# A change to a kernel

A Trainium2 kernel in Tile. Each change is traced through the code before it is run; then its result is given, and at the end why.

## The inputs

From the reference program:

~~~python
D_MODEL = 1024
BATCH = 1
SEQ = 2048
DEPTH = 2
HGRN_HEADS = 4
HGRN_KEY = 128
HGRN_VAL = 128
HGRN_KW = HGRN_HEADS * HGRN_KEY
HGRN_VW = HGRN_HEADS * HGRN_VAL
HGRN_CHUNK = 64
POOL_WINDOWS = (2, 4, 8, 16)
POOL_GROUP = 128
POOL_WIDTH = POOL_GROUP * len(POOL_WINDOWS)
FOX_HEADS = 16
FOX_HEAD_DIM = 64
FOX_WIDTH = FOX_HEADS * FOX_HEAD_DIM
FOX_BLOCK = 128
EVEN_IN = 2 * HGRN_KW + 2 * HGRN_VW + 2 * POOL_WIDTH
EVEN_MIX = HGRN_VW + POOL_WIDTH
ODD_IN = 4 * FOX_WIDTH + FOX_HEADS
N_EVEN = (DEPTH + 1) // 2
N_ODD = DEPTH // 2
EPS = 1e-6
kernel_name = 'hybrid_hgrn2_pool_fox_adaln'
_drawn_inputs = setup_inputs
def setup_inputs(seed: int = 0) -> dict:
    key = jax.random.key(seed)
    ks = jax.random.split(key, 16)
    nrm = jax.random.normal
    f32 = jnp.float32
    return {
        'x': nrm(ks[0], (BATCH, SEQ, D_MODEL), f32),
        'c': nrm(ks[1], (BATCH, D_MODEL), f32),
        'norm_g': 1.0 + 0.05 * nrm(ks[2], (DEPTH, D_MODEL), f32),
        'ada_w': 0.5 * D_MODEL ** -0.5 * nrm(ks[3], (DEPTH, D_MODEL, 3 * D_MODEL), f32),
        'ada_b': 0.02 * nrm(ks[4], (DEPTH, 3 * D_MODEL), f32),
        'hgrn_lb': 0.1 * nrm(ks[5], (DEPTH + 1, HGRN_KW), f32),
        'even_w_in': D_MODEL ** -0.5 * nrm(ks[6], (N_EVEN, D_MODEL, EVEN_IN), f32),
        'hgrn_onorm_g': 1.0 + 0.05 * nrm(ks[7], (N_EVEN, HGRN_VW), f32),
        'pool_w': POOL_GROUP ** -0.5 * nrm(ks[8], (N_EVEN, len(POOL_WINDOWS), POOL_GROUP, POOL_GROUP), f32),
        'pool_scale': 1.0 + 0.05 * nrm(ks[9], (N_EVEN, POOL_WIDTH), f32),
        'even_w_out': EVEN_MIX ** -0.5 * nrm(ks[10], (N_EVEN, EVEN_MIX, D_MODEL), f32),
        'odd_w_in': D_MODEL ** -0.5 * nrm(ks[11], (N_ODD, D_MODEL, ODD_IN), f32),
        'fox_b_f': jax.random.uniform(ks[12], (N_ODD, FOX_HEADS), f32, 1.0, 4.0),
        'fox_qnorm_g': 1.0 + 0.05 * nrm(ks[13], (N_ODD, FOX_HEAD_DIM), f32),
        'fox_knorm_g': 1.0 + 0.05 * nrm(ks[14], (N_ODD, FOX_HEAD_DIM), f32),
        'odd_w_out': FOX_WIDTH ** -0.5 * nrm(ks[15], (N_ODD, FOX_WIDTH, D_MODEL), f32),
    }
def setup_inputs(seed=0):
    import zlib
    import numpy as np
    out = dict(_drawn_inputs(seed))
    spreads = {}
    factors = {'norm_g': 2.843,
     'ada_b': 3.086,
     'hgrn_lb': 7.319,
     'hgrn_onorm_g': 7.71,
     'pool_scale': 8.0,
     'fox_qnorm_g': 8.0,
     'fox_knorm_g': 8.0}
    for name, (base, spread) in spreads.items():
        noise = np.random.default_rng([zlib.crc32(name.encode()), seed]).standard_normal(out[name].shape)
        drawn = base * np.exp(spread * noise) if base else spread * noise
        out[name] = __import__('jax').numpy.asarray(drawn.astype(out[name].dtype))
    for name, factor in factors.items():
        out[name] = (out[name] * factor).astype(out[name].dtype)
    return out
~~~

## The kernel

This version passes the check below. Parts that the changes do not touch are left out, as marked.

~~~python
from contextlib import ExitStack
import concourse.bass as bass
import concourse.tile as tile
from concourse import mybir
from concourse.masks import make_identity
from concourse._compat import with_exitstack
F32 = mybir.dt.float32
F32R = mybir.dt.float32r
BF16 = mybir.dt.bfloat16
U8 = mybir.dt.uint8
AF = mybir.ActivationFunctionType
ALU = mybir.AluOpType
AX = mybir.AxisListType
PSUM = bass.MemoryType.PSUM
DRAM = bass.MemoryType.DRAM
P = 128
T = 2048
D = 1024
ND = D // P
SEG = 512
NSEG = T // SEG
NTB = SEG // P
NH = 16
HD = 64
EPS = 1e-6
NEG = -1e30
@with_exitstack
def trunk(ctx, tc, x, cvec, norm_g, ada_w, ada_b, ada_bg, lbp, w0, w0o, w1, w1f, w1o,
          onorm, poolw, pscale, foxb, qkg, out):
    nc = tc.nc
    V, S, G = nc.vector, nc.scalar, nc.gpsimd
    mm = nc.tensor.matmul
    E = ctx.enter_context
    cp = E(tc.tile_pool(name="cp", bufs=1))
    big = E(tc.tile_pool(name="big", bufs=2))
    wp = E(tc.tile_pool(name="wp", bufs=2))
    xp = E(tc.tile_pool(name="xp", bufs=5))
    qp = E(tc.tile_pool(name="qp", bufs=3))
    kp = E(tc.tile_pool(name="kp", bufs=3))
    tp = E(tc.tile_pool(name="tp", bufs=7))
    sp = E(tc.tile_pool(name="sp", bufs=2))
    ps = E(tc.tile_pool(name="ps", bufs=2, space=PSUM))
    dr = E(tc.tile_pool(name="dr", bufs=1, space=DRAM))
    S.preload_act_table_set("natural_log_exp_and_others")
    def small(shape, name, dt=F32):
        return sp.tile(shape, dt, name=name, tag=name)
    def tmp(name, dt=F32, shape=(P, 512)):
        return tp.tile(list(shape), dt, name=name, tag="tmp")
    def ps_misc(name):
        return ps.tile([P, 512], F32, name=name, tag="misc", bufs=1)
    def ps_pj(name):
        return ps.tile([P, 512], F32, name=name, tag="pj", bufs=2)
    def ps_st(name):
        return ps.tile([P, 512], F32, name=name, tag="st", bufs=2)
    def ps_o(name):
        return ps.tile([P, 512], F32, name=name, tag="o", bufs=1)
    def ps_mx(name):
        return ps.tile([P, 512], F32, name=name, tag="mx", bufs=2)
    def f(ap):
        return ap.bitcast(F32)
    ident = cp.tile([P, P], F32, name="ident")
    make_identity(nc, ident)
    identb = cp.tile([P, P], BF16, name="identb")
    make_identity(nc, identb)
    mq = cp.tile([P, P], BF16, name="mq")
    G.memset(mq, 0.0)
    G.affine_select(out=mq, in_=mq, pattern=[[-1, P]], compare_op=ALU.is_ge, fill=NEG,
                    base=0, channel_multiplier=1)
    mk = cp.tile([P, P], BF16, name="mk")
    G.memset(mk, 0.0)
    G.affine_select(out=mk, in_=mk, pattern=[[1, P]], compare_op=ALU.is_ge, fill=NEG,
                    base=0, channel_multiplier=-1)
    ones = cp.tile([P, P], F32, name="ones")
    V.memset(ones, 1.0 / P)
    one1 = cp.tile([P, 1], F32, name="one1")
    V.memset(one1, 1.0)
    zero1 = cp.tile([P, 1], F32, name="zero1")
    V.memset(zero1, 0.0)
    eps1 = cp.tile([P, 1], F32, name="eps1")
    V.memset(eps1, EPS)
    sel = cp.tile([P, 2, P], F32R, name="sel")
    self32 = tmp("self32", F32, (P, 2, P))
    V.memset(self32, 0.0)
    V.memset(self32[:, 0, 0:HD], 1.0)
    V.memset(self32[:, 1, HD:P], 1.0)
    V.tensor_copy(sel, self32)
    NL = 7
    lmask = cp.tile([P, NL, SEG // 2], U8, name="lmask")
    for lv in range(NL):
        half = 1 << lv
        b = 2 * half
        mf = tmp("lmf")[:, 0:SEG // 2].rearrange("p (c n h) -> p c n h", n=P // b, h=half)
        G.memset(mf, 1.0)
        G.affine_select(out=mf, in_=mf, pattern=[[0, NTB], [-b, P // b], [0, half]],
                        compare_op=ALU.is_ge, fill=0.0, base=0, channel_multiplier=1)
        G.affine_select(out=mf, in_=mf, pattern=[[0, NTB], [b, P // b], [0, half]],
                        compare_op=ALU.is_ge, fill=0.0, base=half - 1, channel_multiplier=-1)
        V.tensor_copy(lmask[:, lv, :].rearrange("p (c n h) -> p c n h", n=P // b, h=half), mf)
    invc = cp.tile([P, 4, 16], F32, name="invc")
    io = tmp("io", mybir.dt.int32)[:, 0:16]
    G.iota(io, pattern=[[1, 16]], base=1, channel_multiplier=0)
# ... lines 102 to 107 left out
    for name, ap in (("cv", cvec), ("ng", norm_g), ("adab", ada_b), ("lbp", lbp), ("onorm", onorm),
                     ("pscale", pscale), ("qkg", qkg)):
        t = cp.tile(list(ap.shape), F32, name="c_" + name)
        nc.sync.dma_start(t, ap)
        col[name] = t
    fb = cp.tile([NH, 1], F32, name="fb")
    nc.sync.dma_start(fb, foxb)
    V.tensor_scalar(col["qkg"][0:HD], col["qkg"][0:HD], HD ** -0.5, None, op0=ALU.mult)
    x1d = dr.tile([T, D], F32, name="x1d")
    k1d = dr.tile([NH, P, T], F32, name="k1d")
    k2d = dr.tile([NH, HD + 4, T], F32, name="k2d")
    vd = dr.tile([NH, P, T // P, P], F32, name="vd")
    cfd = dr.tile([NH, 4, T], F32, name="cfd")
    q4d = dr.tile([4, SEG], F32, name="q4d")
    gd = dr.tile([2, D], F32, name="gd")
# ... lines 123 to 137 left out
        S.activation(r0, r0, AF.Exp, scale=-0.5)
        t = small(sh, "t_" + name)
        V.tensor_tensor(t, r0, r0, op=ALU.mult)
        V.tensor_tensor(t, t, ms, op=ALU.mult)
        V.tensor_scalar(t, t, -0.5, 1.5, op0=ALU.mult, op1=ALU.add)
        V.tensor_tensor(out_t, t, r0, op=ALU.mult)
    def silu_from(out_t, src, t):
        S.activation(t, src, AF.Exp, scale=-1.0)
        S.activation(t, t, AF.Ln, bias=1.0)
        S.activation(t, t, AF.Exp, scale=-1.0)
        V.tensor_tensor(out_t, src, t, op=ALU.mult)
    def split_lo(out_t, full, hi, eng=None):
        (eng or V).tensor_tensor(out_t, full, f(hi), op=ALU.subtract)
    class Steps:
        def __init__(self):
            self.q, self.n = [], 0
        def add(self, gen, n):
            self.q.append(gen)
            self.n += n
        def step(self):
            while self.q:
                try:
                    next(self.q[0])
                    self.n = max(0, self.n - 1)
                    return True
                except StopIteration:
                    self.q.pop(0)
            self.n = 0
            return False
        def drain(self):
            while self.step():
                pass
    def run(gen):
        for _ in gen:
            pass
    def weave(main, nm, fill):
        nf, done = fill.n, 0
        for i, _ in enumerate(main):
            want = min(nf, nf * (i + 1) // nm)
            while done < want and fill.step():
                done += 1
        fill.drain()
    NPRO = 3
# ... lines 181 to 193 left out
    def prep_w(n):
        if n >= len(wseq) or n in wready:
            return
        src = wsrc[wseq[n][0]][wseq[n][1]]
        wt = wp.tile([P, 2, ND, 256], F32R, name="wt", tag="wt")
        for h in range(4):
            sl = slice(2 * h, 2 * h + 2)
            raw = wp.tile([P, 2, 256], F32, name="raw", tag="raw", bufs=2)
            nc.sync.dma_start(raw, src[:, sl, :])
            S.copy(wt[:, 0, sl, :], raw)
            split_lo(wt[:, 1, sl, :], raw, wt[:, 0, sl, :])
        wready[n] = wt
    def next_w(key):
        n = wpos[0]
        assert wseq[n] == key, (wseq[n], key)
        prep_w(n)
        prep_w(n + 1)
        wpos[0] += 1
        return wready.pop(n)
    PASSES = ((0, 0), (0, 1), (1, 0))
    def proj_T(pt, wt, fo, act):
        n = 0
        for d in range(ND):
            for a, b in PASSES:
                mm(pt, wt[:, a, d, fo:fo + P], act[:, d, b, :], start=(n == 0), stop=(n == 3 * ND - 1))
                n += 1
            if d == ND // 2 - 1:
                yield
    def proj_N(pt, wt, act, tb):
        n = 0
        for d in range(ND):
            for a, b in PASSES:
                mm(pt, act[:, d, b, tb * P:(tb + 1) * P], wt[:, a, d, :], start=(n == 0),
                   stop=(n == 3 * ND - 1))
                n += 1
    cond = cp.tile([P, ND], F32, name="cond")
    ct = small([P, ND], "ct")
    silu_from(cond, col["cv"], ct)
    modA = [cp.tile([P, ND], F32, name=f"modA{l}") for l in range(2)]
    modB = [cp.tile([P, ND], F32, name=f"modB{l}") for l in range(2)]
    def ada_cols(l, scratch):
        sc = f(scratch).rearrange("p a b c -> p (a b c)")
        acc = sc[:, 0:2 * D]
        for d in range(ND):
            aw = sc[:, (1 + d % 3) * 2 * D:(2 + d % 3) * 2 * D]
            nc.sync.dma_start(aw, ada_w[l, :, d, 0:2 * D])
            for h in range(2):
                sl = slice(h * D, (h + 1) * D)
                if d == 0:
                    V.tensor_scalar(acc[:, sl], aw[:, sl], cond[:, 0:1], None, op0=ALU.mult)
                else:
                    V.scalar_tensor_tensor(acc[:, sl], aw[:, sl], cond[:, d:d + 1], acc[:, sl],
                                           op0=ALU.mult, op1=ALU.add)
        ada_fin(l, acc)
    def ada_fin(l, acc):
        pm = ps_misc("pm")
        for b in range(16):
            mm(pm[:, b:b + 1], acc[:, b * P:(b + 1) * P], one1, start=True, stop=True)
        V.tensor_tensor(modB[l], pm[:, 0:8], col["adab"][:, l, 0:8], op=ALU.add)
        V.tensor_tensor(modA[l], pm[:, 8:16], col["adab"][:, l, 8:16], op=ALU.add)
        V.scalar_tensor_tensor(modA[l], modA[l], 1.0, col["ng"][:, l, :], op0=ALU.add, op1=ALU.mult)
    def ada_pool(l, c0):
        acc = xp.tile([P, D], F32, name="aacc", tag="xs")
        for d in range(ND):
            aw = xp.tile([P, D], F32, name="aw", tag="xs")
# ... lines 259 to 266 left out
    def ada_gate(l):
        for acc in ada_pool(l, 2 * D):
            yield
        row = xp.tile([1, D], F32, name="grow", tag="xs")
        brow = xp.tile([1, D], F32, name="brow", tag="xs")
        nc.sync.dma_start(brow, ada_bg[l:l + 1, :])
        for c in range(2):
            sl = slice(c * 512, (c + 1) * 512)
            pg = ps_misc("pg")
            mm(pg[0:1, :], one1, acc[:, sl], start=True, stop=True)
            V.tensor_tensor(row[:, sl], pg[0:1, :], brow[:, sl], op=ALU.add)
        nc.sync.dma_start(gd[l:l + 1, :], row)
        yield
    def ada_cols_slow(l):
        for half in range(2):
            for acc in ada_pool(l, half * D):
                yield
            pm = ps_misc("pm1")
            for b in range(8):
                mm(pm[:, b:b + 1], acc[:, b * P:(b + 1) * P], one1, start=True, stop=True)
            dst = modA[l] if half else modB[l]
            V.tensor_tensor(dst, pm[:, 0:8], col["adab"][:, l, half * 8:half * 8 + 8], op=ALU.add)
            yield
        V.scalar_tensor_tensor(modA[l], modA[l], 1.0, col["ng"][:, l, :], op0=ALU.add, op1=ALU.mult)
    def norm_T(l, xt, tb, act):
        ss = small([P, 1], "ss")
        junk = tmp("junk", BF16, (P, D))
        S.activation(junk, xt, AF.Square, accum_out=ss)
        rs = small([P, 1], "rs")
        rsqrt_mean(rs, ss, D, "x")
        xr = xp.tile([P, D], F32, name="xr", tag="xs")
        V.tensor_scalar(xr, xt, rs, None, op0=ALU.mult)
        hf = xp.tile([P, ND, P], F32, name="hf", tag="xs")
        for half in range(2):
            pt = ps_mx("ptr")
            for q in range(4):
                d = 4 * half + q
                nc.tensor.transpose(pt[:, q * P:(q + 1) * P], xr[:, d * P:(d + 1) * P], ident)
            for q in range(4):
                d = 4 * half + q
                S.activation(hf[:, d, :], pt[:, q * P:(q + 1) * P], AF.Identity,
                             scale=modA[l][:, d:d + 1], bias=modB[l][:, d:d + 1])
        hi = act[:, :, 0, tb * P:(tb + 1) * P]
        V.tensor_copy(hi, hf)
        split_lo(act[:, :, 1, tb * P:(tb + 1) * P], hf, hi)
    lb = cp.tile([P, 4], F32, name="lb")
    oml = cp.tile([P, 4], F32, name="oml")
    lm = small([P, 4], "lm")
    V.tensor_reduce(lm, col["lbp"], axis=AX.X, op=ALU.max)
    le = small([P, 4, 3], "le")
    V.tensor_tensor(le, col["lbp"], lm.unsqueeze(2).to_broadcast([P, 4, 3]), op=ALU.subtract)
    S.activation(le, le, AF.Exp)
    V.tensor_reduce(lm, le, axis=AX.X, op=ALU.add)
# ... lines 320 to 322 left out
    st0 = cp.tile([P, 4, P], F32, name="st0")
    V.memset(st0, 0.0)
    ucar = cp.tile([P, 4, 16], F32, name="ucar")
    V.memset(ucar, 0.0)
    def ch(ap):
        return ap.rearrange("p (c t) -> p c t", t=P)
    def hgrn_qf(s, h):
        L = seg0[s]
        wt, act = next_w(("a", QF[h])), L["act"]
        pq = ps_pj("pq")
        yield from proj_T(pq, wt, 0, act)
        qT = qp.tile([P, SEG], F32, name="qT", tag="qa")
        S.copy(qT, pq)
        yield
        pf = ps_pj("pf")
        yield from proj_T(pf, wt, P, act)
        e1, e2 = tmp("e1"), tmp("e2")
        S.activation(e1, pf, AF.Exp, scale=-1.0)
        S.activation(e2, pf, AF.Exp)
        S.activation(e1, e1, AF.Ln, bias=1.0)
        S.activation(e2, e2, AF.Ln, bias=1.0)
        S.activation(e1, e1, AF.Exp, scale=-1.0)
        kT = qp.tile([P, SEG], F32, name="kT", tag="qb")
        S.activation(kT, e2, AF.Exp, scale=-1.0)
        V.tensor_scalar(kT, kT, oml[:, h:h + 1], None, op0=ALU.mult)
        S.activation(e1, e1, AF.Ln, scale=oml[:, h:h + 1], bias=lb[:, h:h + 1])
        cT = kp.tile([P, SEG], F32, name="cT", tag="k1c")
        for c in range(NTB):
            V.tensor_tensor_scan(cT[:, c * P:(c + 1) * P], e1[:, c * P:(c + 1) * P],
                                 zero1.to_broadcast([P, P]), 0.0, op0=ALU.add, op1=ALU.add)
        L["qkc", h] = (qT, kT, cT)
        yield
    def hgrn_v(s, hp):
        L = seg0[s]
        wt, act = next_w(("a", II[hp])), L["act"]
        vn = kp.tile([P, NTB, 256], F32, name="vn", tag="vc")
        for t2 in range(NTB // 2):
            pv = ps_pj("pv")
            for j in range(2):
                proj_N(pv[:, j * 256:(j + 1) * 256], wt, act, 2 * t2 + j)
                yield
            S.copy(vn[:, 2 * t2:2 * t2 + 2, :], pv.rearrange("p (t c) -> p t c", c=256))
        L["v", hp] = vn
    def gates(L, key, name, wkey):
        wt, act = next_w(wkey), L["act"]
        sgs = []
        for j in range(2):
            pg = ps_pj("pgt")
            yield from proj_T(pg, wt, j * P, act)
            sg = qp.tile([P, SEG], F32, name=name, tag="sg", bufs=4)
            silu_from(sg, pg, tmp("sgt"))
            sgs.append(sg)
            yield
        L[key] = sgs
    def hgrn_core(s, h):
        L = seg0[s]
        qT, kT, cT = L["qkc", h]
        vn, hv, sg = L["v", h // 2], (h % 2) * P, L["ga", h // 2][h % 2]
        mix = L["mix"]
        pd = ps_mx("pd")
        for c in range(NTB):
            mm(pd[:, c * P:(c + 1) * P], kT[:, c * P:(c + 1) * P], qT[:, c * P:(c + 1) * P], start=True, stop=True)
        A = tmp("A")
        V.tensor_tensor(ch(A), ch(pd), ident.unsqueeze(1).to_broadcast([P, NTB, P]), op=ALU.mult)
        yield
        for lv in range(NL):
            half = 1 << lv
            b = 2 * half
            nb = SEG // b
            Dt = tmp("Dt")
            c4 = cT.rearrange("p (n two h) -> p n two h", two=2, h=half)
            d4 = Dt.rearrange("p (n two h) -> p n two h", two=2, h=half)
            mid = c4[:, :, 0, half - 1:half].to_broadcast([P, nb, half])
            V.tensor_tensor(d4[:, :, 1, :], c4[:, :, 1, :], mid, op=ALU.subtract)
            V.tensor_tensor(d4[:, :, 0, :], mid, c4[:, :, 0, :], op=ALU.subtract)
            S.activation(Dt, Dt, AF.Exp)
            qt = tmp("qt")
            q4 = qT.rearrange("p (n two h) -> p n two h", two=2, h=half)
            V.tensor_tensor(qt[:, 0:SEG // 2].rearrange("p (n h) -> p n h", h=half), q4[:, :, 1, :],
                            d4[:, :, 1, :], op=ALU.mult)
            G.tensor_tensor(Dt, Dt, kT, op=ALU.mult)
            pl = ps_st("pl")
            for c in range(NTB):
                mm(pl[:, c * 64:(c + 1) * 64], Dt[:, c * P:(c + 1) * P], qt[:, c * 64:(c + 1) * 64],
                   start=True, stop=True)
            a4 = A.rearrange("p (n two h) -> p n two h", two=2, h=half)
            V.copy_predicated(a4[:, :, 1, :], lmask[:, lv, :].rearrange("p (n h) -> p n h", h=half),
                              pl[:, 0:SEG // 2].rearrange("p (n h) -> p n h", h=half))
            yield
        qe = tmp("qe")
        S.activation(qe, cT, AF.Exp)
        V.tensor_tensor(qe, qe, qT, op=ALU.mult)
        ke = tmp("ke")
        last = ch(cT)[:, :, P - 1:P]
        V.tensor_tensor(ch(ke), last.to_broadcast([P, NTB, P]), ch(cT), op=ALU.subtract)
        S.activation(ke, ke, AF.Exp)
        G.tensor_tensor(ke, ke, kT, op=ALU.mult)
        el = small([P, NTB], "el")
        S.activation(el, last.rearrange("p c o -> p (c o)"), AF.Exp)
        pk = ps_misc("pk")
        for c in range(NTB):
            nc.tensor.transpose(pk[:, c * P:(c + 1) * P], ke[:, c * P:(c + 1) * P], ident)
        kn = tmp("kn")
        S.copy(kn, pk)
        yield
        pu = ps_mx("pus")
        for c in range(NTB):
            mm(pu[:, c * P:(c + 1) * P], kn[:, c * P:(c + 1) * P], vn[:, c, hv:hv + P], start=True, stop=True)
        sts = tmp("sts")
        V.tensor_copy(sts[:, 0:P], st0[:, h, :])
        for c in range(NTB):
            dst = st0[:, h, :] if c == NTB - 1 else sts[:, (c + 1) * P:(c + 2) * P]
            V.scalar_tensor_tensor(dst, sts[:, c * P:(c + 1) * P], el[:, c:c + 1], pu[:, c * P:(c + 1) * P],
                                   op0=ALU.mult, op1=ALU.add)
        po = ps_o("po")
        for c in range(NTB):
            sl = slice(c * P, (c + 1) * P)
            mm(po[:, sl], vn[:, c, hv:hv + P], A[:, sl], start=True, stop=False)
            mm(po[:, sl], sts[:, sl], qe[:, sl], start=False, stop=True)
        yield
        sq = tmp("sq")
        S.activation(sq, po, AF.Square)
        pm = ps_misc("pms")
        mm(pm, ones, sq, start=True, stop=True)
        rs = tmp("rsv")
        S.activation(rs, pm, AF.Ln, bias=eps1)
        S.activation(rs, rs, AF.Exp, scale=-0.5)
        og = tmp("og")
        V.scalar_tensor_tensor(og, po, col["onorm"][:, h:h + 1], rs, op0=ALU.mult, op1=ALU.mult)
        G.tensor_tensor(og, og, sg, op=ALU.mult)
        S.copy(mix[:, h, 0, :], og)
        split_lo(mix[:, h, 1, :], og, mix[:, h, 0, :])
        yield
    NCORE = 11
    def pool_u(s, gp):
        L = seg0[s]
        wt, act = next_w(("a", UU[gp])), L["act"]
        us = []
        for j in range(2):
            g = 2 * gp + j
            pu = ps_pj("pu")
            yield from proj_T(pu, wt, j * P, act)
            U = xp.tile([P, D], F32, name="U", tag="xs")[:, 0:SEG + 16]
            V.tensor_copy(U[:, 0:16], ucar[:, g, :])
            S.copy(U[:, 16:], pu)
            V.tensor_copy(ucar[:, g, :], U[:, SEG:SEG + 16])
            cur = U
            for lv in range(g + 1):
                sh = 1 << lv
                lo = 2 * sh - 1
                nx = xp.tile([P, D], F32, name="psum2", tag="xs")[:, 0:SEG + 16]
                V.tensor_tensor(nx[:, lo:], cur[:, lo:], cur[:, lo - sh:SEG + 16 - sh], op=ALU.add)
                cur = nx
            pt = qp.tile([P, SEG], F32, name="pooled", tag="sg", bufs=4)
            V.scalar_tensor_tensor(pt, cur[:, 16:], 1.0 / (2 << g), U[:, 16:], op0=ALU.mult, op1=ALU.subtract)
            if s == 0:
                V.tensor_tensor(pt[:, 0:16], cur[:, 16:32], invc[:, g, :], op=ALU.mult)
                V.tensor_tensor(pt[:, 0:16], pt[:, 0:16], U[:, 16:32], op=ALU.subtract)
            us.append(pt)
            yield
        L["u", gp] = us
    def pool_out(s, gp):
        L = seg0[s]
        mix = L["mix"]
        for j in range(2):
            g = 2 * gp + j
            pw = sp.tile([P, P], F32, name="pw", tag="pw")
            nc.sync.dma_start(pw, poolw[:, g, :])
            pb = ps_misc("pb")
            mm(pb, pw, L["u", gp][j], start=True, stop=True)
            ob = tmp("ob")
            V.scalar_tensor_tensor(ob, pb, col["pscale"][:, g:g + 1], L["gb", gp][j], op0=ALU.mult, op1=ALU.mult)
            S.copy(mix[:, 4 + g, 0, :], ob)
            split_lo(mix[:, 4 + g, 1, :], ob, mix[:, 4 + g, 0, :])
            yield
    seg0 = [dict() for _ in range(NSEG)]
    II, GA, QF, UU, GB = (0, 4), (1, 5), (2, 3, 6, 7), (8, 10), (9, 11)
    def pre0(s):
        L = seg0[s]
        L["act"] = big.tile([P, ND, 2, SEG], F32R, name="h0", tag="act")
        for tb in range(NTB):
            xt = xp.tile([P, D], F32, name="xt", tag="xs")
            nc.sync.dma_start(xt, x[s * SEG + tb * P:s * SEG + (tb + 1) * P, :])
            norm_T(0, xt, tb, L["act"])
            yield
        yield from hgrn_v(s, 0)
        yield from gates(L, ("ga", 0), "sga", ("a", GA[0]))
        yield from hgrn_qf(s, 0)
    NPRE = 4 + 3 * 4
    def layer0(s, extra):
        L = seg0[s]
        L["mix"] = big.tile([P, ND, 2, SEG], F32R, name="mix", tag="act")
        for h in range(4):
            fill = Steps()
            if h == 0:
                fill.add(hgrn_qf(s, 1), 4)
                fill.add(hgrn_v(s, 1), 4)
                fill.add(gates(L, ("ga", 1), "sga", ("a", GA[1])), 4)
            elif h == 1:
                fill.add(hgrn_qf(s, 2), 4)
            elif h == 2:
                fill.add(hgrn_qf(s, 3), 4)
                fill.add(pool_u(s, 0), 4)
                fill.add(gates(L, ("gb", 0), "sgb", ("a", GB[0])), 4)
                fill.add(pool_out(s, 0), 2)
            else:
                fill.add(pool_u(s, 1), 4)
                fill.add(gates(L, ("gb", 1), "sgb", ("a", GB[1])), 4)
                fill.add(pool_out(s, 1), 2)
            for g, n in extra.pop(h, ()):
                fill.add(g, n)
            weave(hgrn_core(s, h), NCORE, fill)
        return L["mix"]
    def out_proj(l, s, mix, src):
        gt = cp.tile([P, D], F32, name="gate", tag="gate")
        nc.sync.dma_start(gt, gd[l:l + 1, :].to_broadcast([P, D]))
        xs = []
        for tb in range(NTB):
            xt = xp.tile([P, D], F32, name="xo", tag="xs")
            nc.sync.dma_start(xt, src[s * SEG + tb * P:s * SEG + (tb + 1) * P, :])
            xs.append(xt)
        for wi in range(4):
            wt = next_w(("bd"[l], wi))
            for t2 in range(NTB // 2):
                py = ps_pj("py")
                for j in range(2):
                    proj_N(py[:, j * 256:(j + 1) * 256], wt, mix, 2 * t2 + j)
                for j in range(2):
                    sl = slice(wi * 256, (wi + 1) * 256)
                    yt = tmp("yt")[:, 0:256]
                    V.tensor_tensor(yt, py[:, j * 256:(j + 1) * 256], gt[:, sl], op=ALU.mult)
                    G.tensor_tensor(xs[2 * t2 + j][:, sl], xs[2 * t2 + j][:, sl], yt, op=ALU.add)
        return xs
    fcar = cp.tile([NH, 1], F32, name="fcar")
    V.memset(fcar, 0.0)
    wf = cp.tile([P, 2, ND, NH], F32R, name="wf")
# ... lines 559 to 573 left out
        S.activation(a, a, AF.Exp, scale=-1.0)
        S.activation(a, a, AF.Ln, bias=1.0)
        V.scalar_tensor_tensor(z, z, 0.0, a, op0=ALU.min, op1=ALU.subtract)
# ... lines 577 to 586 left out
    seg1 = [dict() for _ in range(NSEG)]
    def qk_pair(s, pair, wkey):
        L = seg1[s]
        wt, act = next_w(wkey), L["act"]
        qk = xp.tile([P, NTB, 256], F32, name="qk", tag="xs")
# ... lines 592 to 605 left out
        V.tensor_tensor(q4, q4, rs.unsqueeze(3).to_broadcast([P, NTB, 4, HD]), op=ALU.mult)
        L["qk", pair] = qk
    def v_quad(s, quad, wkey):
        L = seg1[s]
        wt, act = next_w(wkey), L["act"]
        vcs = [kp.tile([P, NTB, 2, P], F32R, name="Vc", tag="vc") for _ in range(2)]
# ... lines 612 to 627 left out
    def inproj(s, quad):
        yield from qk_pair(s, 2 * quad, ("c", 4 * quad))
        yield from qk_pair(s, 2 * quad + 1, ("c", 4 * quad + 1))
        yield from v_quad(s, quad, ("c", 4 * quad + 2))
        yield from gates(seg1[s], ("g", quad), "sg1", ("c", 4 * quad + 3))
    NIN = 16
    def prep(s, h):
        L = seg1[s]
        qk = L["qk", h // 2]
        j = h % 2
        pt = ps_misc("pqkT")
        for tb in range(NTB):
            nc.tensor.transpose(pt[:, tb * P:(tb + 1) * P], qk[:, tb, j * P:(j + 1) * P], ident)
        lo, up = slice(0, HD), slice(HD, P)
        g = col["qkg"]
        Q1 = qp.tile([P, SEG], F32R, name="Q1", tag="qa")
        Q3 = qp.tile([P, SEG], F32R, name="Q3", tag="qb")
        K1 = kp.tile([P, SEG], F32R, name="K1", tag="k1c")
        K2 = kp.tile([P, SEG], F32R, name="K2", tag="k2c")
        S.activation(Q1[lo], pt[lo], AF.Copy, scale=g[lo])
        S.activation(K1[up], pt[up], AF.Copy, scale=g[up])
        V.scalar_tensor_tensor(Q1[up], pt[lo], g[lo], f(Q1[lo]), op0=ALU.mult, op1=ALU.subtract)
        V.scalar_tensor_tensor(K1[lo], pt[up], g[up], f(K1[up]), op0=ALU.mult, op1=ALU.subtract)
        V.tensor_copy(Q3[lo], f(Q1[lo]))
        V.tensor_copy(K2[lo], f(K1[up]))
        nc.sync.dma_start(f(Q3[HD:HD + 4]), q4d)
        nc.sync.dma_start(f(K2[HD:HD + 4]), cfd[h, :, s * SEG:(s + 1) * SEG])
        if s < NSEG - 1:
            nc.sync.dma_start(k1d[h, :, s * SEG:(s + 1) * SEG], f(K1))
            nc.sync.dma_start(k2d[h, :, s * SEG:(s + 1) * SEG], f(K2[0:HD + 4]))
        L["ops", h] = (Q1, Q3, K1, K2)
    def old_k2(h, c):
        K2 = kp.tile([P, SEG], F32R, name="K2o", tag="k2o", bufs=2)
        nc.sync.dma_start(f(K2[0:HD + 4]), k2d[h, :, c * SEG:(c + 1) * SEG])
        return K2
    def max_pass(s, h):
        _, Q3, _, K2 = seg1[s]["ops", h]
        mxs = small([P, NTB, NSEG], "mxs")
        for c in range(s + 1):
            kc = K2 if c == s else old_k2(h, c)
            for i in range(NTB):
                n = SEG if c < s else (i + 1) * P
                pm = ps_mx("pmx")
                mm(pm[:, 0:n], Q3[0:HD + 4, i * P:(i + 1) * P], kc[0:HD + 4, 0:n], start=True, stop=(c < s))
                if c == s:
                    mm(pm[:, i * P:(i + 1) * P], identb, mq, start=False, stop=True)
                V.tensor_reduce(mxs[:, i, c:c + 1], pm[:, 0:n], axis=AX.X, op=ALU.max)
                yield
        m = small([P, NTB], "m")
        V.tensor_reduce(m, mxs[:, :, 0:s + 1], axis=AX.X, op=ALU.max)
        mhl = small([P, 2, NTB], "mhl")
        mh = small([P, NTB], "mh", F32R)
        V.tensor_scalar(mh, m, -1.0, None, op0=ALU.mult)
        V.tensor_copy(mhl[:, 0, :], f(mh))
        V.scalar_tensor_tensor(mhl[:, 1, :], m, -1.0, f(mh), op0=ALU.mult, op1=ALU.subtract)
        pt = ps_misc("pmt")
        nc.tensor.transpose(pt[0:2 * NTB, 0:P], mhl.rearrange("p a b -> p (a b)"), ident)
        mr = sp.tile([2 * NTB, P], F32R, name="mr", tag="mr", bufs=1)
        V.tensor_copy(mr, pt[0:2 * NTB, 0:P])
        nc.sync.dma_start(f(Q3[HD + 2:HD + 4].rearrange("a (b t) -> a b t", t=P)), f(mr))
    def attend(s, h):
        L = seg1[s]
        Q1, Q3, K1, K2 = L["ops", h]
        pair, j = h // 2, h % 2
        vc = L["v", pair]
        la = kp.tile([P, SEG], F32, name="la", tag="la", bufs=1)
        po = ps_o("pov")
        nkb = NTB * (s + 1)
        kb = 0
        for c in range(s + 1):
            if c < s:
                k1 = kp.tile([P, SEG], F32R, name="K1o", tag="k1o", bufs=2)
                nc.sync.dma_start(f(k1), k1d[h, :, c * SEG:(c + 1) * SEG])
                k2 = old_k2(h, c)
                vv = kp.tile([P, NTB, P], F32R, name="Vo", tag="vo", bufs=2)
                nc.sync.dma_start(f(vv), vd[h, :, c * NTB:(c + 1) * NTB, :])
            else:
                k1, k2, vv = K1, K2, vc[:, :, j, :]
            for b in range(NTB):
                q0 = 0 if c < s else b * P
# ... lines 708 to 714 left out
                S.activation(p[:, q0:], st[:, q0:], AF.Exp)
                ph = tmp("ph", F32R)
                S.activation(ph[:, q0:], st[:, q0:], AF.Exp)
                pl = tmp("pl", F32R)
                split_lo(pl[:, q0:], p[:, q0:], ph[:, q0:])
                if kb == 0:
                    V.tensor_copy(la, p)
                else:
                    G.tensor_tensor(la[:, q0:], la[:, q0:], p[:, q0:], op=ALU.add)
                end = kb == nkb - 1
                if end:
                    mm(po[0:HD, q0:], vv[:, b, 0:HD], pl[:, q0:], start=False, stop=False)
                mm(po[:, q0:], vv[:, b, :], ph[:, q0:], start=(kb == 0), stop=end)
                if not end:
                    mm(po[0:HD, q0:], vv[:, b, 0:HD], pl[:, q0:], start=False, stop=False)
                kb += 1
                yield
        if j == 0:
            L["u", pair] = tmp("u")
            L["las"] = []
        u = L["u", pair]
        lo_ = tmp("lo_")
        S.copy(lo_[0:HD], po[HD:P])
        V.tensor_tensor(u[j * HD:(j + 1) * HD], po[0:HD], lo_[0:HD], op=ALU.add)
        lh, ll = tmp("lh", F32R), tmp("ll", F32R)
        S.copy(lh, la)
        split_lo(ll, la, lh)
        L["las"].append((lh, ll))
        if j == 0:
            return
        pL = ps_misc("pL")
        n = 0
        for jj in range(2):
            for part in range(2):
                mm(pL, sel[:, jj, :], L["las"][jj][part], start=(n == 0), stop=(n == 3))
                n += 1
        rl = tmp("rl")
        S.activation(rl, pL, AF.Ln)
        S.activation(rl, rl, AF.Exp, scale=-1.0)
        mix = L["mix"]
        V.tensor_tensor(u, u, rl, op=ALU.mult)
        V.tensor_tensor(u, u, L["g", pair // 2][pair % 2], op=ALU.mult)
        S.copy(mix[:, pair, 0, :], u)
        split_lo(mix[:, pair, 1, :], u, mix[:, pair, 0, :])
    def quad_attention(s, quad):
        for h in range(4 * quad, 4 * quad + 4):
            if h + 2 < NH:
                prep(s, h + 2)
            nxt = max_pass(s, h + 1) if h + 1 < NH else iter(())
            for _ in attend(s, h):
                next(nxt, None)
                yield
            run(nxt)
    def layer1(s, xs):
        L = seg1[s]
        act = L["act"] = big.tile([P, ND, 2, SEG], F32R, name="h1", tag="act")
        for tb in range(NTB):
            nc.sync.dma_start(x1d[s * SEG + tb * P:s * SEG + (tb + 1) * P, :], xs[tb])
            norm_T(1, xs[tb], tb, act)
        run(inproj(s, 0))
        forget_rows(s, act)
        L["mix"] = big.tile([P, ND, 2, SEG], F32R, name="o1", tag="act")
        prep(s, 0)
        run(max_pass(s, 0))
        prep(s, 1)
        for quad in range(4):
            fill = Steps()
            if quad < 3:
                fill.add(inproj(s, quad + 1), NIN)
            elif s + 1 < NSEG:
                fill.add(pre0(s + 1), NPRE)
            weave(quad_attention(s, quad), 16 * (s + 1), fill)
        return L["mix"]
    first = big.tile([P, ND, 2, SEG], F32R, name="ada0", tag="act")
    ada_cols(0, first)
    run(pre0(0))
    for s in range(NSEG):
        extra = {}
        if s == 0:
            extra = {0: [(ada_gate(0), 9)], 1: [(ada_cols_slow(1), 18)], 3: [(ada_gate(1), 9)]}
        mix = layer0(s, extra)
        xs = out_proj(0, s, mix, x)
        mix = layer1(s, xs)
        ys = out_proj(1, s, mix, x1d)
        for tb in range(NTB):
            nc.sync.dma_start(out[s * SEG + tb * P:s * SEG + (tb + 1) * P, :], ys[tb])
def _lay(i):
    import numpy as np
    def tiles(w, order):
        w = np.asarray(w)
        w = w.reshape(ND, P, w.shape[1])
        return np.stack([np.concatenate([w[:, :, a:b] for a, b in cols], axis=2).transpose(1, 0, 2)
                         for cols in order])
    def cols(v, n):
        v = np.asarray(v)
        return v.reshape(n, P).T
    e0, o0 = [], []
    qf = lambda h: [(h * P, (h + 1) * P), (512 + h * P, 512 + (h + 1) * P)]
    for hp in range(2):
        e0.append([(1024 + hp * 256, 1024 + (hp + 1) * 256)])
        e0.append([(1536 + hp * 256, 1536 + (hp + 1) * 256)])
        e0 += [qf(2 * hp), qf(2 * hp + 1)]
    for gp in range(2):
        e0.append([(2048 + gp * 256, 2048 + (gp + 1) * 256)])
        e0.append([(2560 + gp * 256, 2560 + (gp + 1) * 256)])
    for q in range(4):
        for pr in (2 * q, 2 * q + 1):
            o0.append([(a + h * HD, a + (h + 1) * HD) for h in (2 * pr, 2 * pr + 1) for a in (0, D)])
        o0.append([(2 * D + q * 256, 2 * D + (q + 1) * 256)])
        o0.append([(3 * D + q * 256, 3 * D + (q + 1) * 256)])
    quarters = [[(j * 256, (j + 1) * 256)] for j in range(4)]
# ... lines 826 to 846 left out
def kernel(**inputs):
# ... lines 848 to 854 left out
    for name, a in _lay(inputs).items():
        a = _np.ascontiguousarray(a)
        arrays[f"in_{name}_dram"] = a
        args.append(nc.dram_tensor(f"in_{name}_dram", a.shape, _mybir.dt.from_np(a.dtype), kind="ExternalInput").ap())
    args.append(nc.dram_tensor("out_0_dram", (T, D), _mybir.dt.from_np(_np.dtype("float32")), kind="ExternalOutput").ap())
# ... lines 860 to 864 left out
~~~

## The check

Each version is built for the chip and then run in the instruction-level simulator with its race detector on. The run must end, and the outputs must be finite and agree with the reference within bounds. A version can fail by a data race, a semaphore race, a deadlock, NaN or inf, wrong values, a read of memory that it has not written, or a refusal by the build. The simulator fills memory that was never written with NaN and refuses most reads of bytes that still belong to an earlier tile. Tile gives a tile its slot at its first write; tiles of one tag take their slots in the order in which the code first writes them, while other ready work may be reordered; a deadlock over slots is found when the kernel is built.

## Change 1, to the kernel above

~~~diff
--- before.py
+++ after.py
@@ -29,7 +29,10 @@
           onorm, poolw, pscale, foxb, qkg, out):
     nc = tc.nc
     V, S, G = nc.vector, nc.scalar, nc.gpsimd
-    mm = nc.tensor.matmul
+    def mm(*a, **k):
+        return tc.keep_in_program_order(nc.tensor.matmul(*a, **k))
+    def transpose(o, i):
+        return tc.keep_in_program_order(nc.tensor.transpose(o, i, ident[0:i.shape[0], 0:i.shape[0]]))
     E = ctx.enter_context
     cp = E(tc.tile_pool(name="cp", bufs=1))
     big = E(tc.tile_pool(name="big", bufs=2))
@@ -201,7 +204,7 @@
             raw = wp.tile([P, 2, 256], F32, name="raw", tag="raw", bufs=2)
             nc.sync.dma_start(raw, src[:, sl, :])
             S.copy(wt[:, 0, sl, :], raw)
-            split_lo(wt[:, 1, sl, :], raw, wt[:, 0, sl, :])
+            split_lo(wt[:, 1, sl, :], raw, wt[:, 0, sl, :], G if h % 2 else V)
         wready[n] = wt
     def next_w(key):
         n = wpos[0]
@@ -301,11 +304,15 @@
             pt = ps_mx("ptr")
             for q in range(4):
                 d = 4 * half + q
-                nc.tensor.transpose(pt[:, q * P:(q + 1) * P], xr[:, d * P:(d + 1) * P], ident)
+                transpose(pt[:, q * P:(q + 1) * P], xr[:, d * P:(d + 1) * P])
             for q in range(4):
                 d = 4 * half + q
-                S.activation(hf[:, d, :], pt[:, q * P:(q + 1) * P], AF.Identity,
-                             scale=modA[l][:, d:d + 1], bias=modB[l][:, d:d + 1])
+                if q % 2:
+                    V.tensor_scalar(hf[:, d, :], pt[:, q * P:(q + 1) * P], modA[l][:, d:d + 1],
+                                    modB[l][:, d:d + 1], op0=ALU.mult, op1=ALU.add)
+                else:
+                    S.activation(hf[:, d, :], pt[:, q * P:(q + 1) * P], AF.Identity,
+                                 scale=modA[l][:, d:d + 1], bias=modB[l][:, d:d + 1])
         hi = act[:, :, 0, tb * P:(tb + 1) * P]
         V.tensor_copy(hi, hf)
         split_lo(act[:, :, 1, tb * P:(tb + 1) * P], hf, hi)
@@ -384,11 +391,9 @@
             mm(pd[:, c * P:(c + 1) * P], kT[:, c * P:(c + 1) * P], qT[:, c * P:(c + 1) * P], start=True, stop=True)
         A = tmp("A")
         V.tensor_tensor(ch(A), ch(pd), ident.unsqueeze(1).to_broadcast([P, NTB, P]), op=ALU.mult)
-        yield
-        for lv in range(NL):
+        def produce(lv):
             half = 1 << lv
-            b = 2 * half
-            nb = SEG // b
+            nb = SEG // (2 * half)
             Dt = tmp("Dt")
             c4 = cT.rearrange("p (n two h) -> p n two h", two=2, h=half)
             d4 = Dt.rearrange("p (n two h) -> p n two h", two=2, h=half)
@@ -401,6 +406,9 @@
             V.tensor_tensor(qt[:, 0:SEG // 2].rearrange("p (n h) -> p n h", h=half), q4[:, :, 1, :],
                             d4[:, :, 1, :], op=ALU.mult)
             G.tensor_tensor(Dt, Dt, kT, op=ALU.mult)
+            return Dt, qt
+        def score(lv, Dt, qt):
+            half = 1 << lv
             pl = ps_st("pl")
             for c in range(NTB):
                 mm(pl[:, c * 64:(c + 1) * 64], Dt[:, c * P:(c + 1) * P], qt[:, c * 64:(c + 1) * 64],
@@ -408,22 +416,29 @@
             a4 = A.rearrange("p (n two h) -> p n two h", two=2, h=half)
             V.copy_predicated(a4[:, :, 1, :], lmask[:, lv, :].rearrange("p (n h) -> p n h", h=half),
                               pl[:, 0:SEG // 2].rearrange("p (n h) -> p n h", h=half))
+        ready = [produce(0), produce(1)]
+        yield
+        for lv in range(NL):
+            score(lv, *ready.pop(0))
+            if lv + 2 < NL:
+                ready.append(produce(lv + 2))
+            if lv == NL - 2:
+                ke = tmp("ke")
+                last = ch(cT)[:, :, P - 1:P]
+                V.tensor_tensor(ch(ke), last.to_broadcast([P, NTB, P]), ch(cT), op=ALU.subtract)
+                S.activation(ke, ke, AF.Exp)
+                V.tensor_tensor(ke, ke, kT, op=ALU.mult)
+                el = small([P, NTB], "el")
+                S.activation(el, last.rearrange("p c o -> p (c o)"), AF.Exp)
             yield
+        pk = ps_misc("pk")
+        for c in range(NTB):
+            transpose(pk[:, c * P:(c + 1) * P], ke[:, c * P:(c + 1) * P])
+        kn = tmp("kn")
+        S.copy(kn, pk)
         qe = tmp("qe")
         S.activation(qe, cT, AF.Exp)
         V.tensor_tensor(qe, qe, qT, op=ALU.mult)
-        ke = tmp("ke")
-        last = ch(cT)[:, :, P - 1:P]
-        V.tensor_tensor(ch(ke), last.to_broadcast([P, NTB, P]), ch(cT), op=ALU.subtract)
-        S.activation(ke, ke, AF.Exp)
-        G.tensor_tensor(ke, ke, kT, op=ALU.mult)
-        el = small([P, NTB], "el")
-        S.activation(el, last.rearrange("p c o -> p (c o)"), AF.Exp)
-        pk = ps_misc("pk")
-        for c in range(NTB):
-            nc.tensor.transpose(pk[:, c * P:(c + 1) * P], ke[:, c * P:(c + 1) * P], ident)
-        kn = tmp("kn")
-        S.copy(kn, pk)
         yield
         pu = ps_mx("pus")
         for c in range(NTB):
@@ -434,14 +449,15 @@
             dst = st0[:, h, :] if c == NTB - 1 else sts[:, (c + 1) * P:(c + 2) * P]
             V.scalar_tensor_tensor(dst, sts[:, c * P:(c + 1) * P], el[:, c:c + 1], pu[:, c * P:(c + 1) * P],
                                    op0=ALU.mult, op1=ALU.add)
+        yield
         po = ps_o("po")
         for c in range(NTB):
             sl = slice(c * P, (c + 1) * P)
             mm(po[:, sl], vn[:, c, hv:hv + P], A[:, sl], start=True, stop=False)
             mm(po[:, sl], sts[:, sl], qe[:, sl], start=False, stop=True)
-        yield
         sq = tmp("sq")
         S.activation(sq, po, AF.Square)
+        yield
         pm = ps_misc("pms")
         mm(pm, ones, sq, start=True, stop=True)
         rs = tmp("rsv")
@@ -453,7 +469,7 @@
         S.copy(mix[:, h, 0, :], og)
         split_lo(mix[:, h, 1, :], og, mix[:, h, 0, :])
         yield
-    NCORE = 11
+    NCORE = 12
     def pool_u(s, gp):
         L = seg0[s]
         wt, act = next_w(("a", UU[gp])), L["act"]
@@ -496,7 +512,7 @@
             split_lo(mix[:, 4 + g, 1, :], ob, mix[:, 4 + g, 0, :])
             yield
     seg0 = [dict() for _ in range(NSEG)]
-    II, GA, QF, UU, GB = (0, 4), (1, 5), (2, 3, 6, 7), (8, 10), (9, 11)
+    II, GA, QF, UU, GB = (0, 4), (1, 6), (2, 3, 5, 7), (8, 10), (9, 11)
     def pre0(s):
         L = seg0[s]
         L["act"] = big.tile([P, ND, 2, SEG], F32R, name="h0", tag="act")
@@ -512,26 +528,28 @@
     def layer0(s, extra):
         L = seg0[s]
         L["mix"] = big.tile([P, ND, 2, SEG], F32R, name="mix", tag="act")
-        for h in range(4):
-            fill = Steps()
-            if h == 0:
-                fill.add(hgrn_qf(s, 1), 4)
-                fill.add(hgrn_v(s, 1), 4)
-                fill.add(gates(L, ("ga", 1), "sga", ("a", GA[1])), 4)
-            elif h == 1:
-                fill.add(hgrn_qf(s, 2), 4)
-            elif h == 2:
-                fill.add(hgrn_qf(s, 3), 4)
-                fill.add(pool_u(s, 0), 4)
-                fill.add(gates(L, ("gb", 0), "sgb", ("a", GB[0])), 4)
-                fill.add(pool_out(s, 0), 2)
-            else:
-                fill.add(pool_u(s, 1), 4)
-                fill.add(gates(L, ("gb", 1), "sgb", ("a", GB[1])), 4)
-                fill.add(pool_out(s, 1), 2)
-            for g, n in extra.pop(h, ()):
-                fill.add(g, n)
-            weave(hgrn_core(s, h), NCORE, fill)
+        fill = Steps()
+        fill.add(hgrn_qf(s, 1), 6)
+        fill.add(hgrn_v(s, 1), 4)
+        fill.add(hgrn_qf(s, 2), 6)
+        fill.add(gates(L, ("ga", 1), "sga", ("a", GA[1])), 4)
+        for g, n in extra[:1]:
+            fill.add(g, n)
+        fill.add(hgrn_qf(s, 3), 6)
+        for g, n in extra[1:2]:
+            fill.add(g, n)
+        fill.add(pool_u(s, 0), 4)
+        fill.add(gates(L, ("gb", 0), "sgb", ("a", GB[0])), 4)
+        fill.add(pool_u(s, 1), 4)
+        fill.add(pool_out(s, 0), 2)
+        fill.add(gates(L, ("gb", 1), "sgb", ("a", GB[1])), 4)
+        for g, n in extra[2:]:
+            fill.add(g, n)
+        def cores():
+            for h in range(4):
+                yield from hgrn_core(s, h)
+        weave(cores(), 4 * NCORE + 4, fill)
+        run(pool_out(s, 1))
         return L["mix"]
     def out_proj(l, s, mix, src):
         gt = cp.tile([P, D], F32, name="gate", tag="gate")
@@ -637,7 +655,7 @@
         j = h % 2
         pt = ps_misc("pqkT")
         for tb in range(NTB):
-            nc.tensor.transpose(pt[:, tb * P:(tb + 1) * P], qk[:, tb, j * P:(j + 1) * P], ident)
+            transpose(pt[:, tb * P:(tb + 1) * P], qk[:, tb, j * P:(j + 1) * P])
         lo, up = slice(0, HD), slice(HD, P)
         g = col["qkg"]
         Q1 = qp.tile([P, SEG], F32R, name="Q1", tag="qa")
@@ -672,7 +690,8 @@
                 if c == s:
                     mm(pm[:, i * P:(i + 1) * P], identb, mq, start=False, stop=True)
                 V.tensor_reduce(mxs[:, i, c:c + 1], pm[:, 0:n], axis=AX.X, op=ALU.max)
-                yield
+                if c < s or i < NTB - 1:
+                    yield
         m = small([P, NTB], "m")
         V.tensor_reduce(m, mxs[:, :, 0:s + 1], axis=AX.X, op=ALU.max)
         mhl = small([P, 2, NTB], "mhl")
@@ -680,8 +699,9 @@
         V.tensor_scalar(mh, m, -1.0, None, op0=ALU.mult)
         V.tensor_copy(mhl[:, 0, :], f(mh))
         V.scalar_tensor_tensor(mhl[:, 1, :], m, -1.0, f(mh), op0=ALU.mult, op1=ALU.subtract)
+        yield
         pt = ps_misc("pmt")
-        nc.tensor.transpose(pt[0:2 * NTB, 0:P], mhl.rearrange("p a b -> p (a b)"), ident)
+        transpose(pt[0:2 * NTB, 0:P], mhl.rearrange("p a b -> p (a b)"))
         mr = sp.tile([2 * NTB, P], F32R, name="mr", tag="mr", bufs=1)
         V.tensor_copy(mr, pt[0:2 * NTB, 0:P])
         nc.sync.dma_start(f(Q3[HD + 2:HD + 4].rearrange("a (b t) -> a b t", t=P)), f(mr))
@@ -694,6 +714,14 @@
         po = ps_o("pov")
         nkb = NTB * (s + 1)
         kb = 0
+        todo = []
+        def values(b, q0, kb, vv, ph, pl):
+            end = kb == nkb - 1
+            if end:
+                mm(po[0:HD, q0:], vv[:, b, 0:HD], pl[:, q0:], start=False, stop=False)
+            mm(po[:, q0:], vv[:, b, :], ph[:, q0:], start=(kb == 0), stop=end)
+            if not end:
+                mm(po[0:HD, q0:], vv[:, b, 0:HD], pl[:, q0:], start=False, stop=False)
         for c in range(s + 1):
             if c < s:
                 k1 = kp.tile([P, SEG], F32R, name="K1o", tag="k1o", bufs=2)
@@ -721,14 +749,13 @@
                     V.tensor_copy(la, p)
                 else:
                     G.tensor_tensor(la[:, q0:], la[:, q0:], p[:, q0:], op=ALU.add)
-                end = kb == nkb - 1
-                if end:
-                    mm(po[0:HD, q0:], vv[:, b, 0:HD], pl[:, q0:], start=False, stop=False)
-                mm(po[:, q0:], vv[:, b, :], ph[:, q0:], start=(kb == 0), stop=end)
-                if not end:
-                    mm(po[0:HD, q0:], vv[:, b, 0:HD], pl[:, q0:], start=False, stop=False)
+                todo.append((b, q0, kb, vv, ph, pl))
+                if len(todo) > LAG:
+                    values(*todo.pop(0))
                 kb += 1
                 yield
+        for t in todo:
+            values(*t)
         if j == 0:
             L["u", pair] = tmp("u")
             L["las"] = []
@@ -740,13 +767,14 @@
         S.copy(lh, la)
         split_lo(ll, la, lh)
         L["las"].append((lh, ll))
-        if j == 0:
-            return
+    def finish_pair(s, pair):
+        L = seg1[s]
+        u, las = L["u", pair], L["las"]
         pL = ps_misc("pL")
         n = 0
         for jj in range(2):
             for part in range(2):
-                mm(pL, sel[:, jj, :], L["las"][jj][part], start=(n == 0), stop=(n == 3))
+                mm(pL, sel[:, jj, :], las[jj][part], start=(n == 0), stop=(n == 3))
                 n += 1
         rl = tmp("rl")
         S.activation(rl, pL, AF.Ln)
@@ -756,13 +784,21 @@
         V.tensor_tensor(u, u, L["g", pair // 2][pair % 2], op=ALU.mult)
         S.copy(mix[:, pair, 0, :], u)
         split_lo(mix[:, pair, 1, :], u, mix[:, pair, 0, :])
+    LAG = 1
     def quad_attention(s, quad):
+        nb = NTB * (s + 1)
         for h in range(4 * quad, 4 * quad + 4):
             if h + 2 < NH:
                 prep(s, h + 2)
             nxt = max_pass(s, h + 1) if h + 1 < NH else iter(())
-            for _ in attend(s, h):
-                next(nxt, None)
+            next(nxt, None)
+            for i, _ in enumerate(attend(s, h)):
+                if i < nb - 2:
+                    next(nxt, None)
+                if i == nb // 3:
+                    next(nxt, None)
+                if i == 1 and h % 2 == 0 and h > 0:
+                    finish_pair(s, h // 2 - 1)
                 yield
             run(nxt)
     def layer1(s, xs):
@@ -784,14 +820,15 @@
             elif s + 1 < NSEG:
                 fill.add(pre0(s + 1), NPRE)
             weave(quad_attention(s, quad), 16 * (s + 1), fill)
+        finish_pair(s, NH // 2 - 1)
         return L["mix"]
     first = big.tile([P, ND, 2, SEG], F32R, name="ada0", tag="act")
     ada_cols(0, first)
     run(pre0(0))
     for s in range(NSEG):
-        extra = {}
+        extra = []
         if s == 0:
-            extra = {0: [(ada_gate(0), 9)], 1: [(ada_cols_slow(1), 18)], 3: [(ada_gate(1), 9)]}
+            extra = [(ada_gate(0), 9), (ada_cols_slow(1), 18), (ada_gate(1), 9)]
         mix = layer0(s, extra)
         xs = out_proj(0, s, mix, x)
         mix = layer1(s, xs)
@@ -810,10 +847,8 @@
         return v.reshape(n, P).T
     e0, o0 = [], []
     qf = lambda h: [(h * P, (h + 1) * P), (512 + h * P, 512 + (h + 1) * P)]
-    for hp in range(2):
-        e0.append([(1024 + hp * 256, 1024 + (hp + 1) * 256)])
-        e0.append([(1536 + hp * 256, 1536 + (hp + 1) * 256)])
-        e0 += [qf(2 * hp), qf(2 * hp + 1)]
+    two = lambda at, j: [(at + j * 256, at + (j + 1) * 256)]
+    e0 += [two(1024, 0), two(1536, 0), qf(0), qf(1), two(1024, 1), qf(2), two(1536, 1), qf(3)]
     for gp in range(2):
         e0.append([(2048 + gp * 256, 2048 + (gp + 1) * 256)])
         e0.append([(2560 + gp * 256, 2560 + (gp + 1) * 256)])
~~~

### Trace

1. The hunks, in diff order.
 - `mm` and `transpose` go through `tc.keep_in_program_order`; the identity is sliced.
 - `prep_w`: the odd `split_lo` moves to GpSimd (`raw`, `wt`, both SBUF).
 - `norm_T`: odd q reads PSUM `ptr` on VectorE with two [P,1] scalars.
 - `hgrn_core`: `produce`/`score` two levels ahead, `ke`/`el` earlier, a yield added (tags `tmp`, `st`, `misc`, `mx`, `o`).
 - `NCORE` becomes 12; `GA`, `QF` and the `e0` order change.
 - `layer0`: one weave over four cores, with `pool_out(s, 1)` after it (tags `qa`, `qb`, `k1c`, `vc`, `sg`, `pj`).
 - `max_pass`: the yields move.
 - `attend`: `values` lags one block.
 - `finish_pair`: split off and called in the next head (tag `tmp`).
 - `extra` becomes a list.

2. Operands. `split_lo` on G reads `raw` and `wt`, both SBUF, so the rule that GpSimd cannot reach PSUM is not touched. `V.tensor_scalar` on `pt` has one tensor input from PSUM and two F32 scalars of one dtype. Every `transpose` input has 128 partitions, so `ident[0:128, 0:128]` is the old operand. `ident` is assigned before any call. These close.

3. Weight order. New `e0`: 0 v0, 1 g0, 2 qf0, 3 qf1, 4 v1, 5 qf2, 6 g1, 7 qf3, 8 to 11 pool and gb. `II=(0,4)`, `GA=(1,6)`, `QF=(2,3,5,7)` agree. The fill calls `next_w` as 3, 4, 5, 6, 7, 8, 9, 10, 11, and `pre0` takes 0, 1, 2. The order matches.

4. Fill timing, s ≥ 1. Declared n is 6+4+6+4+6+4+4+4+2+4 = 44, and nm = 4*12+4 = 52. Real fill yields: qf1 1-4, v1 5-8, qf2 9-12, ga1 13-16, qf3 17-20, pool_u0 21-24, gb0 25-28, pool_u1 29-32. A core yields 1+7+1+1+1+1 = 12 times. Core 1 starts after step 44*12//52 = 10, and qf1 is done. Core 2 starts after step 20, and `L["ga",1]` is set at step 17. Core 3 starts after step 30, and qf3 is done. No key is missing. `qT` of qf3 is written at step 18, after main yield 22, when core 0 has ended, so the three `qa` slots serve.

5. `tmp` (7 slots) in `hgrn_core`: A plus two pairs is 5 live. A fill step adds at most `e1, e2`, making 7, and `score` comes before the next `produce`. Later A, `kn`, `qe`, `sts` are 4. This fits.

6. `sg` (4 slots) in `layer0`, s ≥ 1. Do the gate tiles fit while core 2 runs? First-write order: ga0 two, ga1 two, pooled two, then sgb0. The pooled tiles take ga0's slots after cores 0 and 1. At sgb0 (step 26, main yield 31) the slots hold ga1[0], ga1[1], pooled0, pooled1. ga1[0] is last read by core 2's `G.tensor_tensor(og, og, sg, ...)`, in its segment for main yield 36. The pooled tiles are read by `pool_out(s, 0)`, at steps 33 and 34. So sgb0's write waits, and its `pgt` bank stays held because `V.tensor_tensor(out_t, src, t, ...)` reads it.

7. Consequence on PE. sgb1 queues behind sgb0 and holds the second `pj` bank. Step 29, at main yield 35 (44*35//52 = 29), issues `pool_u(s, 1)`'s `proj_T` into a third `pj` tile, which waits for a bank. Core 2's matmul for yield 36 comes later in code, and `keep_in_program_order` puts it behind that `proj_T`. Core 2 therefore cannot reach the read that frees ga1[0]: sgb0 waits on core 2, core 2 on `pu`, and `pu` on sgb0. The cycle closes for s ≥ 1. Without the pin, core 2's matmuls could have gone first, so the passing code, which has the same five demands in its h==2 weave, was not bound this way.

8. s = 0 in `layer0`. With n = 80, taking `ada_pool` to yield 8 times (partly left out), `pool_u1` starts at step 56, main yield 37, after core 2's matmuls. The cycle of step 7 is not shown there.

9. `tmp` in `layer1`, at s = 0. `attend` for head 0 leaves `u`, `lh0`, `ll0`; head 1 leaves `lh1`, `ll1`. Formerly the pair was finished before head 2; now `finish_pair(s, 0)` runs in head 2 at `i == 1`, after two blocks. So five `tmp` slots are held when head 2's block 0 writes. That block writes `p`, then `ph`, then `pl`. The line that makes `p` lies in the left-out part; `ph` and `pl` are printed as `tmp`. If `p` is also `tmp`, then 5+3 = 8 exceed 7.

10. Could that resolve by running later work early? `split_lo(pl[:, q0:], p[:, q0:], ph[:, q0:])` reads `p` and `ph`, so neither frees before `pl` has a slot. `lh`/`ll` free after the `pL` matmuls. Those are pinned behind `values(0)`, issued in block 1, which reads block 0's `pl`. `u` waits for `rl`, after `pL`. This is a second cycle, at s = 0, h = 2, given `p` in `tmp`.

11. Odd heads with LAG 1. Held: `u`, `lh0`, `ll0`, `ph0`, `pl0`; block 1 adds up to three. Here `values(0)` needs only block 0's tiles and earlier PE work, so it can issue while `pl1` waits, and its slots return. No cycle there.

12. Remaining places. `L["las"] = []` is reset at the end of head 2, after `finish_pair(s, 0)`. `mix = L["mix"]` stays in `finish_pair`. `values` issues `start=(kb == 0)` first and `stop=end` last, in the pinned order, so the accumulation into `po` holds. `max_pass` still finishes under `run(nxt)` before the next head. The values look right.

13. Weighing. No illegal operand or stale read showed up. Two slot cycles did: `sg`/`pj` in `layer0` for s ≥ 1, from printed lines alone, and `tmp` in `layer1` at s = 0, which depends on where `p` lives. Both rest on PE order being pinned while tiles are held across later matmuls. A deadlock over slots is found when the kernel is built, so it would come before any numeric result. The forecast is a deadlock.

Verdict before the run: it deadlocks (chance of passing: 9 in 100).

### Result

The version deadlocked.

~~~text
DeadlockException: Deadlock detected!
Tile pw_9158 (needed by I-9159, InstDMACopy from kernel.py::506) is waiting for a slot of tag 'pw' (without tag= or offset=, a tile's tag is its name) of pool 'sp' (bufs=2); all of that tag's slots are held by pw_8964, pw_8998.
Tile gate_9174 (needed by I-9175, InstDMACopy from kernel.py::556) is waiting for a slot of tag 'gate' (without tag= or offset=, a tile's tag is its name) of pool 'cp' (bufs=1); all of that tag's slots are held by gate_7247.
Tile Vo_11095 (needed by I-11096, InstDMACopy from kernel.py::731) is waiting for a slot of tag 'vo' of pool 'kp' (bufs=2); all of that tag's slots are held by Vo_10482, Vo_10781.
Tile K2o_10480 (needed by I-10481, InstDMACopy from kernel.py::679) is waiting for a slot of tag 'k2o' of pool 'kp' (bufs=2); all of that tag's slots are held by K2o_10390, K2o_10471.
Tile K1o_11091 (needed by I-11092, InstDMACopy from kernel.py::728) is waiting for a slot of tag 'k1o' of pool 'kp' (bufs=2); all of that tag's slots are held by K1o_10478, K1o_10777.
Tile Q3_4323 (needed by I-4332, InstDMACopy from kernel.py::671) is waiting for a slot of tag 'qb' of pool 'qp' (bufs=3); all of that tag's slots are held by Q3_3587, Q3_3818, Q3_4064.
Tile pl_4092 (needed by I-4093, InstTensorTensor from kernel.py::153) is waiting for a slot of tag 'tmp' of pool 'tp' (bufs=7); all of that tag's slots are held by lh_3803, lh_4049, ll_3804, ll_4050, p_4088, ph_4090, u_3799.
Tile K2_4325 (needed by I-4333, InstDMACopy from kernel.py::672) is waiting for a slot of tag 'k2c' of pool 'kp' (bufs=3); all of that tag's slots are held by K2_3589, K2_3820, K2_4066.
Tile raw_4375 (needed by I-4376, InstDMACopy from kernel.py::205) is waiting for a slot of tag 'raw' (without tag= or offset=, a tile's tag is its name) of pool 'wp' (bufs=2); all of that tag's slots are held by raw_4367, raw_4371.
[cut]
~~~

## Trying a fix

Steps 9 and 10: `pl_4092` waits on seven `tmp` slots, held by `u_3799`, `lh_3803`, `ll_3804`, `lh_4049`, `ll_4050`, `p_4088`, `ph_4090`. The pair must finish before head 2's first block. Step 7's `sg` cycle needs room too; `k2c` is idle in `layer0`. The message is cut.

~~~diff
--- before.py
+++ after.py
@@ -490,5 +490,5 @@
                 V.tensor_tensor(nx[:, lo:], cur[:, lo:], cur[:, lo - sh:SEG + 16 - sh], op=ALU.add)
                 cur = nx
-            pt = qp.tile([P, SEG], F32, name="pooled", tag="sg", bufs=4)
+            pt = kp.tile([P, SEG], F32, name="pooled", tag="k2c")
             V.scalar_tensor_tensor(pt, cur[:, 16:], 1.0 / (2 << g), U[:, 16:], op0=ALU.mult, op1=ALU.subtract)
             if s == 0:
@@ -793,4 +793,6 @@
             nxt = max_pass(s, h + 1) if h + 1 < NH else iter(())
             next(nxt, None)
+            if h % 2 == 0 and h > 0:
+                finish_pair(s, h // 2 - 1)
             for i, _ in enumerate(attend(s, h)):
                 if i < nb - 2:
@@ -798,6 +800,4 @@
                 if i == nb // 3:
                     next(nxt, None)
-                if i == 1 and h % 2 == 0 and h > 0:
-                    finish_pair(s, h // 2 - 1)
                 yield
             run(nxt)
~~~

Five held `tmp` tiles plus `rl` make six before block 0 writes. In `layer0`, `sg` holds two `ga1` and two `sgb0` tiles, so the gates no longer wait for core 2. The fourth pooled tile waits for `pool_out(s, 0)`, but its `pj` bank is already free. No SBUF is added. The left-out fill lines may take more `tmp` slots under the pinned order, and later segments were never reached; passing is still likelier. Chance of passing: 77 in 100.

The patched version passed the check.

The run confirms that both patched places together build and give right values; it was not run on a chip. No hunk was tested alone, so the `k2c` move is not proven. "Must finish before head 2's first block" is too strong: `finish_pair` at `i == 0` would issue `pL` before `values(0)`. The patch cures the `tmp` fault and gives up issuing the pair's end two blocks into the next head.

## Why change 1 failed

The deciding rule, seven slots under one tag with none free, is in the message; the order comes from the code. `keep_in_program_order` holds the `pL` matmuls behind `values(0)`, which reads a tile that has no slot yet. The earlier kernel finished the pair inside the odd head's `attend`, before head 2's blocks, and did not pin its matmuls.

On a chip. The build stops while the instructions are being ordered, so no program exists and nothing reaches a chip.

The trace in hindsight. The forecast was right. Steps 9 and 10 decided it, and both hold.

Step 9 rested on a left-out line, "If `p` is also `tmp`"; `p_4088` among the holders settles that it is.

The `sg`/`pj` cycle of steps 6 and 7 recounts (step 26 at main yield 31, step 29 at 35, the freeing read at 36), but no printed line of the message names either tag, so the message does not confirm it. The patched version lacks it: the pooled tiles sit in `k2c`, so gb0's two tiles take ga0's slots in `sg`. Its pass does not show that this move was needed. Step 8 assumed eight yields for the partly left-out `ada_pool`.

To carry over. When a change pins the matmul order and moves the reader of held tiles into a later loop trip, count the tag's slots at each block written before that reader: held tiles plus the block's own must fit, unless the reader that frees one, or the matmul it waits for, comes, in the pinned order, before every matmul that reads or first writes a tile still waiting for a slot or bank.
